# A change to a kernel

A Trainium2 kernel in raw Bass. Each change is traced through the code before it is run; then its result is given, and at the end why.

## The inputs

From the reference program:

~~~python
D_MODEL = 1024
BATCH = 1
SEQ = 256
DEPTH = 1
DEC_BATCH = 1
DEC_SEQ = 2048
PAST_LEN = 128
ATT_HEADS = 8
KV_HEADS = 2
HEAD_DIM = 64
GQA_GROUP = ATT_HEADS // KV_HEADS
ATT_W = ATT_HEADS * HEAD_DIM
WINDOW = 128
BLOCK = 128
N_BUCKETS = 32
MAX_DIST = 128
HY_CH = D_MODEL - ATT_W
SHORT_K = 3
FILTER_HIDDEN = 64
N_BANDS = 16
POS_DIM = 1 + 2 * N_BANDS
FAST_DECAY_PCT = 0.3
SLOW_DECAY_PCT = 1.5
DECAY_TARGET = 1e-2
IN_W = 3 * HY_CH + (ATT_HEADS + 2 * KV_HEADS) * HEAD_DIM
D_FF = -(-8 * D_MODEL // (3 * 256)) * 256
EPS = 1e-6
kernel_name = "hymba_style_hyena_window_gqa_encoder"
_drawn_inputs = setup_inputs
def setup_inputs(seed: int = 0) -> dict:
    key = jax.random.key(seed)
    ks = jax.random.split(key, 24)
    nrm = lambda k, shape, s: jax.random.normal(k, shape, jnp.float32) * s
    return {
        "x_prompt": nrm(ks[0], (BATCH, SEQ, D_MODEL), 1.0),
        "x_sample": nrm(ks[1], (DEC_BATCH, DEC_SEQ, D_MODEL), 1.0),
        "norm1": 1.0 + nrm(ks[2], (DEPTH, D_MODEL), 0.02),
        "w_in": nrm(ks[3], (DEPTH, D_MODEL, IN_W), D_MODEL ** -0.5),
        "conv_w": nrm(ks[4], (DEPTH, SHORT_K, 3 * HY_CH), SHORT_K ** -0.5),
        "conv_b": nrm(ks[5], (DEPTH, 3 * HY_CH), 0.02),
        "f_w1": nrm(ks[6], (DEPTH, POS_DIM, FILTER_HIDDEN), POS_DIM ** -0.5),
        "f_b1": nrm(ks[7], (DEPTH, FILTER_HIDDEN), 0.02),
        "f_freq": 1.0 + nrm(ks[8], (DEPTH, FILTER_HIDDEN), 0.02),
        "f_w2": nrm(ks[9], (DEPTH, FILTER_HIDDEN, FILTER_HIDDEN), FILTER_HIDDEN ** -0.5),
        "f_b2": nrm(ks[10], (DEPTH, FILTER_HIDDEN), 0.02),
        "f_w3": nrm(ks[11], (DEPTH, FILTER_HIDDEN, 2 * HY_CH), FILTER_HIDDEN ** -0.5),
        "hy_skip": nrm(ks[12], (DEPTH, HY_CH), 1.0),
        "q_gain": 1.0 + nrm(ks[13], (DEPTH, HEAD_DIM), 0.02),
        "k_gain": 1.0 + nrm(ks[14], (DEPTH, HEAD_DIM), 0.02),
        "sink": nrm(ks[15], (DEPTH, ATT_HEADS), 0.5),
        "rel_bias": nrm(ks[16], (N_BUCKETS, ATT_HEADS), 0.5),
        "hy_gain": 1.0 + nrm(ks[17], (DEPTH, HY_CH), 0.02),
        "at_gain": 1.0 + nrm(ks[18], (DEPTH, ATT_W), 0.02),
        "w_out": nrm(ks[19], (DEPTH, D_MODEL, D_MODEL), D_MODEL ** -0.5),
        "norm2": 1.0 + nrm(ks[20], (DEPTH, D_MODEL), 0.02),
        "w_gate_up": nrm(ks[21], (DEPTH, D_MODEL, 2 * D_FF), D_MODEL ** -0.5),
        "w_down": nrm(ks[22], (DEPTH, D_FF, D_MODEL), D_FF ** -0.5),
    }
def setup_inputs(seed=0):
    import zlib
    import numpy as np
    out = dict(_drawn_inputs(seed))
    spreads = {}
    factors = {'conv_b': 3.008,
     'f_b1': 3.137,
     'f_freq': 5.406,
     'f_b2': 2.736,
     'q_gain': 5.386,
     'k_gain': 5.625,
     'sink': 8.0,
     'hy_gain': 5.013,
     'at_gain': 5.449,
     'norm2': 5.226}
    for name, (base, spread) in spreads.items():
        noise = np.random.default_rng([zlib.crc32(name.encode()), seed]).standard_normal(out[name].shape)
        drawn = base * np.exp(spread * noise) if base else spread * noise
        out[name] = __import__('jax').numpy.asarray(drawn.astype(out[name].dtype))
    for name, factor in factors.items():
        out[name] = (out[name] * factor).astype(out[name].dtype)
    return out
~~~

## The kernel

This version passes the check below. Parts that the changes do not touch are left out, as marked.

~~~python
import math
from contextlib import ExitStack
import concourse.bass as bass
from concourse import mybir
P = 128
D = 1024
KT = D // P
LS, LP = 2048, 256
T = LS + LP
NTT = T // P
CH = 384
NCH = T // CH
HY = 512
CT = HY // P
HEADS, KVH, HD = 8, 2, 64
FF = 2816
FT = FF // P
N1, N2 = 128, 16
NOCT = P // 8
# ... lines 20 to 34 left out
class Room:
# ... lines 36 to 42 left out
    def sem(self, name):
        self.own.append(self.ctx.enter_context(self.nc.semaphore(f"{self.tag}_{name}")))
        return self.own[-1]
    def sems(self, name, n):
        return [self.sem(f"{name}{i}") for i in range(n)]
    def dma_sem(self, name):
        return self.nc.alloc_semaphore(f"{self.tag}_{name}")
# ... lines 50 to 79 left out
        self.nc, self.tag, self.end = nc, tag, base
# ... lines 81 to 85 left out
def front(nc, x, w_in, norm1, conv, gains, block_ones, ident_in, z, f_w1, f_w2, f_w3, f_cols, skip, decay, fwd, inv, p_fwd, p_inv, dft16,
          u_rows, y_rows, x0_dram, qk_dram, v_dram, f_dram, kp_dram, k_dram, a_dram, z_dram):
    NG, ROUNDS = 3, 6
    GT = NTT // NG
    WD = GT * P + 4
    HT = T // 2
    NU = 24
    def units_of(r):
        return 8 if r < NG else 10
    def first_unit(r):
        return 8 * r if r <= NG else 8 * NG + 10 * (r - NG)
# ... lines 97 to 109 stand in the diff
        return r % NG == NG - 1 and c == 1
    def kept(r, c):
# ... lines 112 to 118 stand in the diff
        return r % NG < NG - 1
    def turn_number(r, j):
        return 7 * r - (r >= NG) + j
# ... lines 122 to 127 left out
    def u_number(e):
        return 2 * (e // 4) + e % 4 - 2 if 2 <= e % 4 and e < 16 * NG else None
    def columns(n):
        if n < NU:
# ... lines 132 to 143 stand in the diff
        norm(1)
        weights(0)
        turn(0, 0)
        norm(2)
# ... lines 148 to 162 stand in the diff
                now[0] = event(r, i, 0)
                u_turn(now[0])
# ... lines 165 to 192 stand in the diff
        pass
    with ExitStack() as ctx:
# ... lines 195 to 204 left out
        ident = pr.sb("ident", [P, P])
        ones = pr.sb("ones", [P, P])
        cw = pr.sb("cw", [P, 3, CT, 4])
        gq = pr.sb("gq", [P, 2])
        stat = pr.sb("stat", [P, 2, 3])
        eps = pr.sb("eps", [P, 1])
        cx = pr.sb("cx", [P, 2, 2, CH + 2])
# ... lines 212 to 215 left out
        arg = fi.sb("arg", [64, T])
        turns = fi.sb("turns", [64, T])
        w3in = fi.sb("w3in", [P, 2, HY])
        w3hi = fi.sb("w3hi", [P, 2, HY], F32R)
        w3lo = fi.sb("w3lo", [P, 2, HY], F32R)
# ... lines 221 to 224 left out
        w3 = h
# ... lines 226 to 229 left out
        feat = fi.sb("feat", [P, NTT, P])
# ... lines 231 to 235 left out
        sa = fs.sb("a", [P, 2, 4, HY])
        sahi = fs.sb("ahi", [P, 2, 4, HY], F32R)
        salo = fs.sb("alo", [P, 2, 4, HY], F32R)
# ... lines 239 to 247 left out
        oc = qe.sb("oc", [P, 2, CH])
# ... lines 249 to 272 left out
        acc = r.ps("acc", [P, 2, 512])
# ... lines 274 to 280 stand in the diff
        raw_in, w_high, w_low = r.sems("raw_in", 2), r.sem("w_high"), r.sem("w_low")
# ... lines 282 to 288 stand in the diff
        hidden, phased, wrapped, waved = f.sem("hidden"), f.sem("phased"), f.sems("wrapped", 2), f.sem("waved")
        w3_sum, w3_high, w3_low = f.sem("w3_sum"), f.sem("w3_high"), f.sem("w3_low")
        feat_zero, feat_first = f.sem("feat_zero"), f.sem("feat_first")
        f_high, f_low, made, weighed, weighted = (f.sem(n) for n in ("f_high", "f_low", "made", "weighed", "weighted"))
        h_high, h_low = f.sem("h_high"), f.sem("h_low")
# ... lines 294 to 300 stand in the diff
        u_high, u_low, u_spectral, uo_re, uo_im = (y.sem(n) for n in ("u_high", "u_low", "u_spectral", "uo_re", "uo_im"))
        uo_stored, zo_stored, rows_stored = y.dma_sems("uo_stored", 2), y.dma_sems("zo_stored", 2), y.dma_sems("rows_stored", 2)
        ha_in, hk_in, ha_high, ha_low = y.sems("ha_in", 2), y.sems("hk_in", 2), y.sem("ha_high"), y.sem("ha_low")
        h_spectral, product, y_summed, y_high, y_low = (y.sem(n) for n in ("h_spectral", "product", "y_summed", "y_high", "y_low"))
        returned, z_copied = y.sem("returned"), y.sem("z_copied")
        z_in, z_high, z_low, itab_in = y.sems("z_in", 2), y.sem("z_high"), y.sem("z_low"), y.dma_sems("itab_in", 2)
        inverse_done, rows_copied = y.sem("inverse_done"), y.sem("rows_copied")
        mlp = gen[0:64, 0:3, 0:CH]
        NJ = NOCT + 2
        def thirds(tile64):
# ... lines 311 to 330 stand in the diff
                if t == 4:
                    wave_end(1, 1)
                made_step(t)
                yield
                weigh_step(t)
                yield
            for k in range(2):
                prompt(k)
                yield
            yield
            first_eighth()
# ... lines 342 to 350 stand in the diff
            first_u()
            yield
# ... lines 353 to 369 left out
        with nc.Block() as block:
            @block.sync
            def _(sp):
# ... lines 373 to 387 left out
                def turn(rd, j):
                    n = GT * rd + j + 5
                    if j < GT and n < ROUNDS * GT:
                        bring_x(n)
                def weights(n):
                    if n + 1 < first_unit(ROUNDS) and n:
                        bring_w(n + 1)
# ... lines 395 to 408 stand in the diff
                def store_rows(m):
                    tok, k = (GT * (m // 8) + 3 * (m % 2)) * P, m % 8 // 2
                    sp.wait_ge(u_copied, m + 1)
                    sp.dma_start(u_rows[tok:tok + CH, k * P:(k + 1) * P].rearrange("(j p) c -> p j c", p=P), ust[:, m % 2]).then_inc(u_stored[m % 2], 16)
# ... lines 413 to 419 left out
                def wave(half, layer):
                    if half == 0 and layer == 0:
                        sp.dma_start(skip_row[:].rearrange("o (k p) -> o k p", k=CT), skip_across, allow_slow_non_contiguous=True).then_inc(skip_in, 16)
                def made_step(t):
# ... lines 424 to 441 stand in the diff
                    src = u_samples[t] if t < N2 else u_rows[t * P:(t + 1) * P, :]
                    sp.dma_start(us[:, t % 2, :], src).then_inc(us_in[t % 2], 16)
                def first_u():
                    for s in range(2):
                        sp.wait_ge(u_stored[s], 16 * NU // 2)
# ... lines 447 to 487 left out
                        bring_z(t + 2)
# ... lines 489 to 497 stand in the diff
                bring_w(1)
                for dst, src in ((cw[:], conv), (gq[:], gains), (ones[:], block_ones)):
                    sp.dma_start(dst, src).then_inc(consts, 16)
                for dst, src in ((zt[:], z), (w1[:], f_w1), (w2[:], f_w2), (cols[:], f_cols), (w3in[0:64, 0], f_w3[:, 0:HY]),
                                 (w3in[0:64, 1], f_w3[:, HY:2 * HY]), (w3in[64:128, 1], f_w3[:, HY:2 * HY])):
                    sp.dma_start(dst, src).then_inc(f_consts, 16)
                for s in range(2):
# ... lines 505 to 516 stand in the diff
            def _(pool):
                def evict(rd, i, c):
                    if rd < NG and i % 2:
                        n = CH + 2 if split_chunk(rd, c) else CH
                        pool.wait_ge(hyena_out, hyena_number(rd, i, c) + 1)
# ... lines 522 to 534 stand in the diff
                    pool.tensor_tensor(a, part, a, ALU.add).then_inc(wrapped[1], 1)
                    pool.wait_ge(wrapped[1], n + 4)
                    pool.tensor_scalar(part, w, -TWO_PI_LO, None, ALU.mult).then_inc(wrapped[1], 1)
                    pool.wait_ge(wrapped[1], n + 5)
                    pool.tensor_tensor(a, part, a, ALU.add).then_inc(wrapped[1], 1)
# ... lines 540 to 555 left out
                def made_step(t):
# ... lines 557 to 560 left out
                def weigh_step(t):
                    if 2 <= t < N2 + 2:
                        store_part(2 * (t - 2))
                def prompt(k):
# ... lines 565 to 569 left out
                def store_k(t):
# ... lines 571 to 577 stand in the diff
                        bring_ut(0)
                        bring_ut(1)
                        pool.dma_start(ptable[:], p_fwd).then_inc(ptable_in, 16)
# ... lines 581 to 627 left out
                bring_table(1)
# ... lines 629 to 635 stand in the diff
            @block.tensor
            def _(pe):
# ... lines 638 to 643 left out
                def turn(rd, j):
                    n = GT * rd + j
                    pe.wait_ge(scaled, n + 1)
                    if rd > NG and j == 0:
                        pe.wait_ge(roots, 10 * (rd - NG))
                    for h in range(2):
                        bank_free(h)
                        for k in range(4):
                            last = pe.transpose(turned[:, h, k * P:(k + 1) * P], xs[:, n % 5, (4 * h + k) * P:(4 * h + k + 1) * P], ident[:])
                        last.then_inc(x_turned, 1)
                        turns_so_far[h] = 2 * turn_number(rd, j) + h + 1
# ... lines 655 to 666 left out
                def square_sums(m):
                    pe.wait_ge(squared, m + 1)
                    if m >= 2:
                        pe.wait_ge(roots, m - 1)
                    else:
                        bank_free(m)
                    pe.matmul(turned[:, m % 2, 0:CH], ones[:], sq[:, m % 2, :], start=True, stop=True).then_inc(sums, 1)
# ... lines 674 to 679 left out
                def first_half(rd, i, c):
# ... lines 681 to 687 left out
                    if e >= 2:
                        before = unit_of(e - 2)
                        if is_hyena(before[0], before[1]):
                            pe.wait_ge(hyena_out, hyena_number(*before) + 1)
                        else:
                            pe.wait_ge(other_out, other_number(*before) + 1)
# ... lines 694 to 702 stand in the diff
                        pe.wait_ge(f_consts, 16 * 7)
                    if layer:
# ... lines 705 to 722 left out
                def made_step(t):
# ... lines 724 to 735 left out
                def weigh_step(t):
                    if 2 <= t < N2 + 2:
                        transform(2 * (t - 2) + 1)
                def prompt(k):
                    pe.wait_ge(h_low, NTT)
                    for c in range(2):
                        pe.wait_ge((copied_a, copied_v)[c], 2 * N2 + k)
                        for n in range(2):
                            pe.wait_ge(table_in[n], 16 * (N2 // 2) + 32 * (k + 1))
                            o = slice(c * P, (c + 1) * P)
# ... lines 746 to 766 stand in the diff
                        pe.wait_ge(out_v, NOCT - 1 + t)
# ... lines 768 to 823 left out
                pe.wait_ge(ident_here, 16)
# ... lines 825 to 831 stand in the diff
                def norm(n):
                    act.wait_ge(x_in[n % 5], 16 * (n // 5 + 1))
                    if n:
                        act.wait_ge(summed, n)
                    if n >= 2:
                        act.wait_ge(scaled, n - 1)
                    act.activation(junk[:], xs[:, n % 5, :], ACT.Square, accum_out=stat[:, n % 2, 0:1]).then_inc(summed, 1)
                    act.wait_ge(summed, n + 1)
                    act.activation(stat[:, n % 2, 1:2], stat[:, n % 2, 0:1], ACT.Sqrt, scale=1.0 / D, bias=eps[:]).then_inc(rooted, 1)
# ... lines 841 to 845 left out
                def turn(rd, j):
                    q = turn_number(rd, j)
                    if rd and j < 2:
                        act.wait_ge(unit_done, 2 * first_unit(rd) - 1)
                        if j == 0 and rd != NG:
                            act.copy(xhi[:, :, 0:1], xhi[:, :, GT * P:GT * P + 1].bitcast(F32)).then_inc(edge_high, 1)
                    elif rd:
                        act.wait_ge(unit_done, 2 * first_unit(rd))
                    for h in range(2):
                        act.wait_ge(x_turned, 2 * q + h + 1)
                        got = turned[:, h, :].rearrange("p (k c) -> p k c", k=4)
                        if j == GT:
                            act.copy(xhi[:, 4 * h:4 * h + 4, GT * P + 1:GT * P + 2], got[:, :, 0:1]).then_inc(x_high, 1)
                        else:
                            act.copy(xhi[:, 4 * h:4 * h + 4, place(rd, j):place(rd, j) + P], got).then_inc(x_high, 1)
# ... lines 861 to 873 left out
                def evict(rd, i, c):
                    act.wait_ge(unit_done, event(rd, i, c) + 1)
                    if is_hyena(rd, i):
                        n = CH + 2 if split_chunk(rd, c) else CH
                        if rd < NG:
                            typ, k, m = i % 2, i // 2, 8 * rd + i // 2 * 2 + c
                            w, to = cw[:, typ, k, :], cx[:, typ, c, 0:n]
# ... lines 881 to 891 stand in the diff
                        return
                    m, j = query_number(rd, i, c), other_number(rd, i, c)
                    if j == 0:
# ... lines 895 to 901 stand in the diff
                    else:
                        dst = qc[:, m % 3, :]
                        if m >= 3:
                            act.wait_ge(normed, m - 2)
# ... lines 906 to 912 stand in the diff
                        act.activation(sq[:, m % 2, :], dst, ACT.Square).then_inc(squared, 1)
                    if 10 * (rd - NG) < m <= 10 * (rd - NG + 1):
                        root(m - 1)
                def wave(half, layer):
                    if half == 0 and layer == 0:
                        act.wait_ge(w3_sum, 4)
                        act.copy(w3hi[:], w3[:]).then_inc(w3_high, 1)
                def wave_end(half, layer):
                    n = 2 * layer + half
                    act.wait_ge(wrapped[half], (6 if half else 4) * (layer + 1))
                    a = half_of(arg, half)
                    if layer == 0:
                        act.activation(a, a, ACT.Sin).then_inc(waved, 1)
                        return
                    tiles = feat[0:64, NTT // 2 * half:NTT // 2 * (half + 1), :]
                    act.activation(tiles.rearrange("p a b -> p (a b)"), a, ACT.Sin).then_inc(waved, 1)
                    act.wait_ge(waved, n + 1)
                    act.wait_ge(feat_zero, 1)
                    t = N2 * half
                    act.copy(feat[64:128, t, 0:1], feat[0:64, t, 0:1]).then_inc(feat_first, 1)
                    act.wait_ge(feat_first, half + 1)
                    if half == 0:
                        feature_high(0)
# ... lines 936 to 944 left out
                def made_step(t):
# ... lines 946 to 954 left out
                def weigh_step(t):
                    if 2 <= t < N2 + 2:
# ... lines 957 to 972 stand in the diff
                    act.copy(sout[:, t % 2, 0, :], gen[:, 2 * (t % 2), :]).then_inc(out_a, 1)
                def u_part(t):
# ... lines 975 to 977 left out
                    act.copy(uhi[:, t % 2], us[:, t % 2]).then_inc(u_high, 1)
# ... lines 979 to 1023 left out
                def z_step(t):
                    if t + 1 < N2:
                        z_part(t + 1)
                    act.wait_ge(inverse_done, t + 1)
                    if t >= 2:
# ... lines 1029 to 1037 stand in the diff
                def norm(n):
                    if n == 0:
                        dve.wait_ge(gbc_in, 16)
                    dve.wait_ge(rooted, n + 1)
                    dve.reciprocal(stat[:, n % 2, 2:3], stat[:, n % 2, 1:2]).then_inc(inverted, 1)
                    dve.wait_ge(inverted, n + 1)
                    dve.scalar_tensor_tensor(xs[:, n % 5, :], xs[:, n % 5, :], stat[:, n % 2, 2:3], gbc[:], ALU.mult, ALU.mult).then_inc(scaled, 1)
# ... lines 1045 to 1047 left out
                def turn(rd, j):
# ... lines 1049 to 1068 left out
                def finish(m):
# ... lines 1070 to 1072 left out
                    if m >= 2:
                        dve.wait_ge(q_out[m % 2], 16 * (m // 2))
                    if m == 0:
                        dve.wait_ge(gain_ready, 1)
                    gain = gq[:, 1:2] if m % 10 >= 8 else gq[:, 0:1]
                    dve.scalar_tensor_tensor(oc[:, m % 2, :], qc[:, m % 3, :], gain, rt[:, m % 2, :], ALU.mult, ALU.mult).then_inc(normed, 1)
                def evict(rd, i, c):
# ... lines 1080 to 1086 stand in the diff
                        dve.wait_ge(tapped, j + 1)
                        dve.scalar_tensor_tensor(to, acc[:, c, 2:2 + n], w[:, 2:3], to, ALU.mult, ALU.add).then_inc(hyena_out, 1)
                    elif 10 * (rd - NG) < query_number(rd, i, c) <= 10 * (rd - NG + 1):
# ... lines 1090 to 1105 stand in the diff
                    if layer:
                        dve.wait_ge(waved, half + 1)
                    dve.tensor_scalar(thirds(a), mlp, cols[:, 2 * layer:2 * layer + 1], cols[:, 1:2], ALU.add, ALU.mult).then_inc(phased, 1)
                    if half:
                        return
                    dve.wait_ge(phased, n + 1)
# ... lines 1112 to 1117 stand in the diff
                    dve.scalar_tensor_tensor(a, w, -TWO_PI_LO, a, ALU.mult, ALU.add).then_inc(wrapped[0], 1)
                def wave_end(half, layer):
                    if half == 0 and layer:
                        feature_low(0)
# ... lines 1122 to 1129 left out
                def made_step(t):
# ... lines 1131 to 1134 left out
                def weigh_step(t):
# ... lines 1136 to 1138 left out
                    if t < NTT:
# ... lines 1140 to 1144 left out
                        if t % N2 == 0:
                            dve.wait_ge(skip_in, 16)
                            dve.wait_ge(weighed, t + 1)
                            dve.tensor_tensor(h[0:1, 0, :], h[0:1, 0, :], skip_row[:], ALU.add)
                        dve.tensor_tensor(h[:, 1, :], gen[:, 1, :], dec[:, t % 2, :], ALU.mult).then_inc(weighted, 1)
                    if 2 <= t < N2 + 2:
# ... lines 1151 to 1164 stand in the diff
                    dve.tensor_copy(sout[:, t % 2, 1, :], gen[:, 2 * (t % 2) + 1, :]).then_inc(out_v, 1)
                def u_part(t):
                    dve.wait_ge(u_high, t + 1)
                    dve.tensor_tensor(ulo[:, t % 2], us[:, t % 2], uhi[:, t % 2].bitcast(F32), ALU.subtract).then_inc(u_low, 1)
# ... lines 1169 to 1207 left out
                dve.memset(eps[:], EPS).then_inc(set_up, 1)
                for part in (xhi, xlo):
                    dve.memset(part[:, :, 0:1].bitcast(F32), 0.0).then_inc(set_up, 1)
# ... lines 1211 to 1217 stand in the diff
        r.clear()
def bias_rows(nc, rel_bias, onehot, flip, ident_in, qk_dram, v_dram, r_dram, bias, ks2, vs2):
    with ExitStack() as ctx:
# ... lines 1221 to 1226 left out
        ident = r.sb("ident", [P, P])
# ... lines 1228 to 1230 left out
        turn = r.ps("turn", [P, 2, 512])
# ... lines 1232 to 1291 left out
def attend(nc, sink, ident_in, qk_dram, bias, ks2, vs2, yt):
# ... lines 1293 to 1305 left out
    with ExitStack() as ctx:
        r = Room(nc, ctx, "at")
        ident = r.sb("ident", [P, P])
# ... lines 1309 to 1313 left out
        stat = r.sb("stat", [P, 2, 6, HEADS])
# ... lines 1315 to 1319 left out
        turn = r.ps("turn", [P, 2, 512])
# ... lines 1321 to 1325 left out
        turned, p_high, p_low, weighted, done = (r.sem(n) for n in ("turned", "p_high", "p_low", "weighted", "done"))
# ... lines 1327 to 1545 left out
        ident = r.sb("ident", [P, P])
# ... lines 1547 to 1549 left out
        stat = r.sb("stat", [P, 2, 4])
# ... lines 1551 to 1553 left out
        y_in, y_turned, gated = r.sems("y_in", 2), r.sem("y_turned"), r.sem("gated")
        consts, set_up, w_in, w_high, w_low = r.sem("consts"), r.sem("set_up"), r.sems("w_in", 4), r.sem("w_high"), r.sem("w_low")
# ... lines 1556 to 1595 left out
                def turn(t, s, b):
                    pe.wait_ge(y_in[s], 32 * b + 32)
                    at_least(pe, gated, t - 1)
                    for k in range(CT):
                        last = pe.transpose(back[:, s, k, :], yr[:, s, k * P:(k + 1) * P], ident[:])
                    last.then_inc(y_turned, 1)
# ... lines 1602 to 1687 left out
def feed_forward(nc, h_dram, norm2, w_gate_up, w_down, ident_in, y):
    G, GT = 3, NTT // 3
# ... lines 1690 to 1694 left out
        ident = r.sb("ident", [P, P])
        gbc = r.sb("gbc", [P, D])
        eps = r.sb("eps", [P, 1])
# ... lines 1698 to 1710 left out
        stat = r.sb("stat", [P, 2, 3])
# ... lines 1712 to 1714 left out
        consts, set_up = r.sem("consts"), r.sem("set_up")
# ... lines 1716 to 1719 left out
        hidden, bent, gated, a_high, a_low = (r.sem(n) for n in ("hidden", "bent", "gated", "a_high", "a_low"))
        lowered, added = r.sem("lowered"), r.sem("added")
        def groups(engine, tokens, tile_step, chunk_step, last_chunk, tile_step_first=True):
# ... lines 1723 to 1876 left out
                def norm(g, j):
                    n = GT * g + j
                    dve.wait_ge(rooted, n + 1)
                    dve.reciprocal(stat[:, j % 2, 2:3], stat[:, j % 2, 1:2]).then_inc(inverted, 1)
                    dve.wait_ge(inverted, n + 1)
                    dve.scalar_tensor_tensor(xs[:, j % 2, :], h[:, j, :], stat[:, j % 2, 2:3], gbc[:], ALU.mult, ALU.mult).then_inc(scaled, 1)
# ... lines 1883 to 1919 left out
    u_rows, y_rows, x0_dram = scratch(nc, "u_rows", (T, HY)), scratch(nc, "y_rows", (T, HY)), scratch(nc, "x0_dram", (CT, P, T))
    qk_dram, v_dram = scratch(nc, "qk_dram", (5, P, T)), scratch(nc, "v_dram", (P, T))
    f_dram, k_dram = scratch(nc, "f_dram", (N2, P, 4 * HY)), scratch(nc, "k_dram", (NOCT, P, 2 * HY))
# ... lines 1923 to 1970 left out
    turn = 2 * np.pi * np.outer(n2, n2) / N2
# ... lines 1972 to 2019 left out
~~~

## The check

Each version is built for the chip and then run in the instruction-level simulator with its race detector on. The run must end, and the outputs must be finite and agree with the reference within bounds. A version can fail by a data race, a semaphore race, a deadlock, NaN or inf, wrong values, a read of memory that it has not written, or a refusal by the build. The simulator fills memory that was never written with NaN and refuses most reads of bytes that still belong to an earlier tile.

## Change 1, to the kernel above

~~~diff
--- before.py
+++ after.py
@@ -97,13 +97,15 @@
     def event(r, i, c):
         return 2 * (first_unit(r) + i) + c
     def is_hyena(r, i):
-        return r < NG or i < CT
+        return r < NG or not 2 <= i < 8
+    def x0_tile(i):
+        return i if i < 2 else i - 6
     def hyena_number(r, i, c):
-        return event(r, i, c) if r < NG else 2 * NU + 2 * CT * (r - NG) + 2 * i + c
+        return event(r, i, c) if r < NG else 2 * NU + 2 * CT * (r - NG) + 2 * x0_tile(i) + c
     def other_number(r, i, c):
-        return 12 * (r - NG) + 2 * (i - CT) + c
+        return 12 * (r - NG) + 2 * (i - 2) + c
     def query_number(r, i, c):
-        return 10 * (r - NG) + 2 * (i - CT) + c
+        return 10 * (r - NG) + 2 * (i - 2) + c
     def window(r, c):
         return slice(CH * c, CH * c + CH + (4 if r % NG == NG - 1 and c else 2))
     def split_chunk(r, c):
@@ -112,7 +114,7 @@
         return [(0, P, 0), (P, CH, 1)] if split_chunk(r, c) else [(0, CH, 0)]
     def x0_stores(r, k, c):
         g = r - NG
-        return CT * g + k if c == 0 or g < NG - 1 else CT * g + 2 * k
+        return 2 * g + k // 2 if c == 0 or g < NG - 1 else 2 * g + k // 2 * 2
     def place(r, j):
         return 1 + j * P + (r % NG == NG - 1 and j >= 4)
     def peeks(r):
@@ -132,12 +134,12 @@
             i = n % 8
             return [((1 + i % 2) * HY + i // 2 * P, P, 0)]
         i = (n - NU) % 10
-        if i < CT:
-            return [(i * P, P, 0)]
-        if i < 2 * CT:
-            base = 3 * HY + (i - CT) * HD
+        if i < 2 or i >= 8:
+            return [(x0_tile(i) * P, P, 0)]
+        if i < 6:
+            base = 3 * HY + (i - 2) * HD
             return [(base, HD, 0), (base + 4 * HD, HD, HD)]
-        return [(3 * HY + (HEADS + 2 * (i - 2 * CT)) * HD, P, 0)]
+        return [(3 * HY + (HEADS + 2 * (i - 6)) * HD, P, 0)]
     def course(now, norm, weights, turn, u_turn, first_half, second_half, evict):
         UN = first_unit(ROUNDS)
         norm(0)
@@ -148,15 +150,20 @@
         turn(0, 1)
         norm(3)
         for r in range(ROUNDS):
+            end = units_of(r) - 1
             turn(r, 2)
-            turn(r, 3)
             if r:
                 evict(r - 1, units_of(r - 1) - 1, 1)
+                norm(GT * r + GT - 1)
                 yield
             else:
                 norm(GT - 2)
+            turn(r, 3)
+            if r:
+                yield
+            else:
+                norm(GT - 1)
             for i in range(units_of(r)):
-                last = i == units_of(r) - 1
                 n = first_unit(r) + i
                 if n + 1 < UN:
                     weights(n + 1)
@@ -165,28 +172,28 @@
                 first_half(r, i, 0)
                 if i == 0:
                     turn(r, 4)
-                    norm(GT * r + GT - 1)
                     if r < ROUNDS - 1:
                         norm(GT * r + GT)
                 yield
+                if i == 0:
+                    turn(r, 5)
                 second_half(r, i, 0)
                 evict(r, i, 0)
-                if i == 0:
-                    turn(r, 5)
-                    if peeks(r):
-                        turn(r, 6)
+                if i == 0 and peeks(r):
+                    turn(r, 6)
                 if 1 <= i <= 4 and r < ROUNDS - 1:
                     norm(GT * r + GT + i)
-                if last and r < ROUNDS - 1:
+                if i == end and r < ROUNDS - 1:
                     turn(r + 1, 0)
-                    turn(r + 1, 1)
                 yield
                 now[0] = event(r, i, 1)
                 u_turn(now[0])
                 first_half(r, i, 1)
+                if i == end and r < ROUNDS - 1:
+                    turn(r + 1, 1)
                 yield
                 second_half(r, i, 1)
-                if not (last and r < ROUNDS - 1):
+                if i < end or r == ROUNDS - 1:
                     evict(r, i, 1)
                     yield
     def nothing(*_):
@@ -274,7 +281,7 @@
         turned = r.ps("turned", [P, 2, 512])
         gen = r.ps("gen", [P, 4, 512])
         gbc_in, ident_here, consts = r.sem("gbc_in"), r.sem("ident_here"), r.sem("consts")
-        set_up, gain_ready, edge_high, edge_low = r.sem("set_up"), r.sem("gain_ready"), r.sem("edge_high"), r.sem("edge_low")
+        set_up, warm, gain_ready, edge_high, edge_low = r.sem("set_up"), r.sem("warm"), r.sem("gain_ready"), r.sem("edge_high"), r.sem("edge_low")
         x_in = r.sems("x_in", 5)
         summed, rooted, inverted, scaled = (r.sem(n) for n in ("summed", "rooted", "inverted", "scaled"))
         x_turned, x_high, x_low = r.sem("x_turned"), r.sem("x_high"), r.sem("x_low")
@@ -282,7 +289,7 @@
         unit_done, hyena_out, other_out = r.sem("unit_done"), r.sem("hyena_out"), r.sem("other_out")
         centred, tapped, gated = r.sem("centred"), r.sem("tapped"), r.sem("gated")
         u_turned, u_copied, u_stored = r.sem("u_turned"), r.sem("u_copied"), r.sems("u_stored", 2)
-        x0_out, q_out, v_out = r.sems("x0_out", 2), r.sems("q_out", 2), r.sems("v_out", 2)
+        x0_out, q_out, v_out = [r.sems("x0_out_a", 2), r.sems("x0_out_b", 2)], r.sems("q_out", 2), r.sems("v_out", 2)
         squared, sums, roots, recips, normed = (r.sem(n) for n in ("squared", "sums", "roots", "recips", "normed"))
         f = Room(nc, ctx, "fi")
         f_consts, skip_in = f.sem("f_consts"), f.sem("skip_in")
@@ -294,7 +301,7 @@
         dec_in, table_in = f.sems("dec_in", 2), f.dma_sems("table_in", 2)
         spectral, copied_a, copied_v = f.sem("spectral"), f.sem("copied_a"), f.sem("copied_v")
         stored = f.dma_sems("stored", 2)
-        g_in, a_in, a_high, a_low = f.dma_sem("g_in"), f.sems("a_in", 2), f.sem("a_high"), f.sem("a_low")
+        g_in, a_in, a_high, a_low = f.dma_sem("g_in"), f.sems("a_in", 4), f.sem("a_high"), f.sem("a_low")
         eighths, out_a, out_v, k_stored = f.sem("eighths"), f.sem("out_a"), f.sem("out_v"), f.dma_sems("k_stored", 2)
         y = Room(nc, ctx, "hy")
         us_in, ut_in, ptable_in, pinv_in = y.sems("us_in", 2), y.dma_sems("ut_in", 2), y.dma_sem("ptable_in"), y.dma_sem("pinv_in")
@@ -311,20 +318,26 @@
             return tile64.rearrange("p (a c) -> p a c", a=3)
         def half_of(tile64, half):
             return tile64[:, HT * half:HT * half + HT]
-        def side(now, wave, wave_end, made_step, weigh_step, prompt, first_eighth, eighth_a, eighth_b,
+        def side(now, wave, wave_mid, wave_end, made_step, weigh_step, prompt, first_eighth, eighth,
                  first_u, u_step, product_step, return_step, first_z, z_step):
+            while now[0] < 2:
+                yield
             wave(0, 0)
             yield
+            wave_mid(0, 0)
             wave(1, 0)
             yield
+            wave_mid(1, 0)
+            wave_end(0, 0)
             yield
-            wave_end(0, 0)
             wave(0, 1)
             yield
+            wave_mid(0, 1)
             yield
             wave_end(1, 0)
             wave(1, 1)
             yield
+            wave_mid(1, 1)
             wave_end(0, 1)
             yield
             for t in range(NTT + 1):
@@ -342,9 +355,10 @@
             yield
             yield
             for t in range(NOCT):
-                eighth_a(t)
+                eighth(t, 0)
                 yield
-                eighth_b(t)
+                eighth(t, 1)
+                yield
                 yield
             while now[0] < 2 * NU + 3:
                 yield
@@ -395,14 +409,15 @@
                 def store(rd, i, c):
                     g = rd - NG
                     to = CH * (2 * g + c)
-                    if i < CT:
+                    if is_hyena(rd, i):
+                        k = x0_tile(i)
                         sp.wait_ge(hyena_out, hyena_number(rd, i, c) + 1)
                         for a0, a1, o in kept(rd, c):
-                            sp.dma_start(x0_dram[i, :, to + a0:to + a1], cx[:, 0, c, a0 + o:a1 + o]).then_inc(x0_out[c], 16)
-                    elif i < units_of(rd) - 1:
+                            sp.dma_start(x0_dram[k, :, to + a0:to + a1], cx[:, k % 2, c, a0 + o:a1 + o]).then_inc(x0_out[k % 2][c], 16)
+                    elif i < 7:
                         m = query_number(rd, i, c)
                         sp.wait_ge(normed, m + 1)
-                        sp.dma_start(qk_dram[i - CT, :, to:to + CH], oc[:, m % 2, :]).then_inc(q_out[m % 2], 16)
+                        sp.dma_start(qk_dram[i - 2, :, to:to + CH], oc[:, m % 2, :]).then_inc(q_out[m % 2], 16)
                     else:
                         sp.wait_ge(other_out, other_number(rd, i, c) + 1)
                         sp.dma_start(v_dram[:, to:to + CH], vc[:, c, :]).then_inc(v_out[c], 16)
@@ -424,18 +439,20 @@
                     if 1 <= t < NTT - 1:
                         sp.wait_ge(weighted, t)
                         sp.dma_start(dec[:, (t + 1) % 2, :], decay[t + 1]).then_inc(dec_in[(t + 1) % 2], 16)
-                def bring_a(t):
-                    if t >= 2:
-                        sp.wait_ge(a_low, t - 1)
-                    sp.dma_start(sa[:, t % 2].rearrange("p q c -> p (q c)"), f_dram[:, 8 * t:8 * t + 8, :]).then_inc(a_in[t % 2], 16)
+                def bring_a(n):
+                    t, c = n // 2, n % 2
+                    if n >= 4:
+                        sp.wait_ge(a_low, n - 3)
+                    sp.dma_start(sa[:, t % 2, 2 * c:2 * c + 2].rearrange("p q c -> p (q c)"),
+                                 f_dram[:, 8 * t:8 * t + 8, 2 * HY * c:2 * HY * (c + 1)]).then_inc(a_in[n % 4], 16)
                 def first_eighth():
                     for s in range(2):
                         sp.wait_ge(stored[s], 16 * (N2 + 1))
-                    bring_a(0)
-                    bring_a(1)
-                def eighth_a(t):
-                    if t + 2 < NOCT:
-                        bring_a(t + 2)
+                    for n in range(4):
+                        bring_a(n)
+                def eighth(t, c):
+                    if 2 * t + c + 4 < 2 * NOCT:
+                        bring_a(2 * t + c + 4)
                 def bring_u(t):
                     if t >= 2:
                         sp.wait_ge(u_low, t - 1)
@@ -489,9 +506,9 @@
                 skip_across = skip.rearrange("p (o k) -> o k p", o=1)
                 u_samples = u_rows[0:LS].rearrange("(a b) c -> b a c", b=N2)
                 bring_x(0)
-                sp.dma_start(ident[:], ident_in).then_inc(ident_here, 16)
                 sp.dma_start(gbc[:], norm1.partition_broadcast(P)).then_inc(gbc_in, 16)
                 bring_x(1)
+                sp.dma_start(ident[:], ident_in).then_inc(ident_here, 16)
                 bring_w(0)
                 for n in range(2, 5):
                     bring_x(n)
@@ -505,12 +522,13 @@
                     sp.dma_start(dec[:, s, :], decay[s]).then_inc(dec_in[s], 16)
                 now = [0]
                 woven(course(now, nothing, weights, turn, nothing, nothing, second_half, nothing),
-                      side(now, wave, nothing, made_step, nothing, nothing, first_eighth, eighth_a, nothing,
+                      side(now, wave, nothing, nothing, made_step, nothing, nothing, first_eighth, eighth,
                            first_u, u_step, product_step, return_step, first_z, z_step))
                 for c in range(2):
                     store(ROUNDS - 1, units_of(ROUNDS - 1) - 1, c)
                 for c in range(2):
-                    sp.wait_ge(x0_out[c], 16 * x0_stores(ROUNDS - 1, CT, c))
+                    for s in range(2):
+                        sp.wait_ge(x0_out[s][c], 16 * x0_stores(ROUNDS - 1, CT, c))
                     sp.wait_ge(q_out[c], 16 * 15)
                     sp.wait_ge(v_out[c], 16 * NG)
             @block.gpsimd
@@ -522,13 +540,26 @@
                         pool.tensor_tensor(cx[:, 1, c, 0:n], cx[:, 0, c, 0:n], cx[:, 1, c, 0:n], ALU.mult).then_inc(gated, 1)
                 def wave(half, layer):
                     if half == 0:
+                        if layer == 0:
+                            pool.wait_ge(f_consts, 16 * 7)
+                            pool.tensor_tensor(w3[0:64, 0, :], w3in[0:64, 0, :], w3in[0:64, 1, :], ALU.add).then_inc(w3_sum, 1)
+                            pool.tensor_tensor(w3[0:64, 1, :], w3in[0:64, 0, :], w3in[0:64, 1, :], ALU.subtract).then_inc(w3_sum, 1)
+                            pool.tensor_scalar(w3[64:128, 0, :], w3in[64:128, 1, :], -1.0, None, ALU.mult).then_inc(w3_sum, 1)
+                            pool.tensor_copy(w3[64:128, 1, :], w3in[64:128, 1, :]).then_inc(w3_sum, 1)
+                            pool.wait_ge(w3_sum, 4)
+                            pool.memset(feat[64:128], 0.0).then_inc(feat_zero, 1)
+                            pool.wait_ge(feat_zero, 1)
                         return
                     n, a, w = 6 * layer, half_of(arg, 1), half_of(turns, 1)
-                    part = feat[0:64, NTT // 2:NTT, :].rearrange("p a b -> p (a b)")
                     pool.wait_ge(phased, 2 * layer + 2)
                     pool.tensor_scalar(w, a, 0.15915494309189535, ROUNDER, ALU.mult, ALU.add).then_inc(wrapped[1], 1)
                     pool.wait_ge(wrapped[1], n + 1)
                     pool.tensor_scalar(w, w, -ROUNDER, None, ALU.add).then_inc(wrapped[1], 1)
+                def wave_mid(half, layer):
+                    if half == 0:
+                        return
+                    n, a, w = 6 * layer, half_of(arg, 1), half_of(turns, 1)
+                    part = feat[0:64, NTT // 2:NTT, :].rearrange("p a b -> p (a b)")
                     pool.wait_ge(wrapped[1], n + 2)
                     pool.tensor_scalar(part, w, -TWO_PI_HI, None, ALU.mult).then_inc(wrapped[1], 1)
                     pool.wait_ge(wrapped[1], n + 3)
@@ -571,7 +602,9 @@
                     pool.wait_ge(out_a, t + 1)
                     pool.wait_ge(out_v, t + 1)
                     pool.dma_start(k_dram[t], sout[:, t % 2].rearrange("p a c -> p (a c)")).then_inc(k_stored[t % 2], 16)
-                def eighth_a(t):
+                def eighth(t, c):
+                    if c:
+                        return
                     if t:
                         store_k(t - 1)
                     if t == 2:
@@ -629,7 +662,7 @@
                 pool.dma_start(g16[:], dft16).then_inc(g_in, 16)
                 now = [0]
                 woven(course(now, nothing, nothing, nothing, nothing, nothing, nothing, evict),
-                      side(now, wave, nothing, made_step, weigh_step, prompt, nothing, eighth_a, nothing,
+                      side(now, wave, wave_mid, nothing, made_step, weigh_step, prompt, nothing, eighth,
                            first_u, u_step, product_step, return_step, first_z, z_step))
                 for s in range(2):
                     pool.wait_ge(rows_stored[s], 8 * N2)
@@ -694,9 +727,8 @@
                     half_chunk(rd, i, c, range(4))
                 def second_half(rd, i, c):
                     half_chunk(rd, i, c, range(4, KT)).then_inc(unit_done, 1)
-                    if rd >= NG and (i > CT or i == CT and c):
-                        if query_number(rd, i, c) <= 10 * (rd - NG + 1):
-                            square_sums(query_number(rd, i, c) - 1)
+                    if rd >= NG and 2 <= i < 8 and 10 * (rd - NG) < query_number(rd, i, c) <= 10 * (rd - NG + 1):
+                        square_sums(query_number(rd, i, c) - 1)
                 def wave(half, layer):
                     n = 2 * layer + half
                     if n == 0:
@@ -746,21 +778,16 @@
                             last = triple(pe, gen[:, 2 + c, :], (table[:, n, 0, o], table[:, n, 1, o]), (hhi[:, n, c], hlo[:, n, c]), n == 0, n == 1)
                         last.then_inc(spectral, 1)
                 def eighth(t, c):
+                    if t == 0:
+                        pe.wait_ge(g_in, 16)
+                        pe.wait_ge(weighted, NTT)
+                        pe.wait_ge((copied_a, copied_v)[c], 2 * N2 + 2)
                     if t >= 2:
                         pe.wait_ge((out_a, out_v)[c], t - 1)
-                    if t == 0:
-                        pe.wait_ge((copied_a, copied_v)[c], 2 * N2 + 2)
+                    pe.wait_ge(a_low, 2 * t + c + 1)
                     for n, (m, q) in enumerate((((0, 0), (2, 1)), ((1, 2), (0, 3)))[c]):
                         last = triple(pe, gen[:, 2 * (t % 2) + c, :], (g16[:, m, 0], g16[:, m, 1]), (sahi[:, t % 2, q], salo[:, t % 2, q]), n == 0, n == 1)
                     last.then_inc(eighths, 1)
-                def eighth_a(t):
-                    if t == 0:
-                        pe.wait_ge(g_in, 16)
-                        pe.wait_ge(weighted, NTT)
-                    pe.wait_ge(a_low, t + 1)
-                    eighth(t, 0)
-                def eighth_b(t):
-                    eighth(t, 1)
                 def u_step(t):
                     if t < 2:
                         pe.wait_ge(out_a, NOCT - 1 + t)
@@ -825,7 +852,7 @@
                 pe.wait_ge(set_up, 5)
                 now = [0]
                 woven(course(now, nothing, nothing, turn, u_turn, first_half, second_half, nothing),
-                      side(now, wave, nothing, made_step, weigh_step, prompt, nothing, eighth_a, eighth_b,
+                      side(now, wave, nothing, nothing, made_step, weigh_step, prompt, nothing, eighth,
                            nothing, u_step, product_step, return_step, nothing, z_step))
             @block.scalar
             def _(act):
@@ -881,11 +908,12 @@
                             if m >= 2:
                                 act.wait_ge((gated, u_turned)[typ], m - 1)
                         else:
-                            w, to = cw[:, 2, i, :], cx[:, 0, c, 0:n]
-                            if rd == NG and i == 0:
-                                act.wait_ge(gated, NU)
+                            k = x0_tile(i)
+                            w, to = cw[:, 2, k, :], cx[:, k % 2, c, 0:n]
+                            if rd == NG and k < 2:
+                                act.wait_ge((gated, u_turned)[k], NU)
                             else:
-                                act.wait_ge(x0_out[c], 16 * x0_stores(rd, i, c))
+                                act.wait_ge(x0_out[k % 2][c], 16 * x0_stores(rd, k, c))
                         if rd == 0 and i == 0:
                             act.wait_ge(consts, 16 * 3)
                         act.activation(to, acc[:, c, 1:1 + n], ACT.Identity, bias=w[:, 3:4], scale=w[:, 1:2]).then_inc(centred, 1)
@@ -895,7 +923,7 @@
                         for s in range(2):
                             act.wait_ge(k_stored[s], 8 * NOCT)
                         act.wait_ge(eighths, 2 * NOCT)
-                    if i == units_of(rd) - 1:
+                    if i == 7:
                         dst = vc[:, c, :]
                         if rd > NG:
                             act.wait_ge(v_out[c], 16 * (rd - NG))
@@ -906,7 +934,7 @@
                     for a0, a1, o in kept(rd, c):
                         last = act.copy(dst[:, a0:a1], acc[:, c, 1 + a0 + o:1 + a1 + o])
                     last.then_inc(other_out, 1)
-                    if i < units_of(rd) - 1:
+                    if i < 7:
                         act.wait_ge(other_out, j + 1)
                         if m >= 2:
                             act.wait_ge(sums, m - 1)
@@ -957,16 +985,20 @@
                         part_out(2 * (t - 2) + 1)
                 def prompt(k):
                     part_out(2 * N2 + k)
-                def eighth_high(t):
-                    act.wait_ge(a_in[t % 2], 16 * (t // 2) + 16)
-                    if t >= 2:
-                        act.wait_ge(eighths, 2 * (t - 1))
-                    act.copy(sahi[:, t % 2], sa[:, t % 2]).then_inc(a_high, 1)
+                def eighth_high(n):
+                    act.wait_ge(a_in[n % 4], 16 * (n // 4) + 16)
+                    if n >= 4:
+                        act.wait_ge(eighths, n - 3)
+                    o = slice(n % 2 * 2, n % 2 * 2 + 2)
+                    act.copy(sahi[:, n // 2 % 2, o], sa[:, n // 2 % 2, o]).then_inc(a_high, 1)
                 def first_eighth():
                     eighth_high(0)
-                def eighth_a(t):
+                    eighth_high(1)
+                def eighth(t, c):
                     if t + 1 < NOCT:
-                        eighth_high(t + 1)
+                        eighth_high(2 * t + c + 2)
+                    if c:
+                        return
                     act.wait_ge(eighths, 2 * t + 1)
                     if t >= 2:
                         act.wait_ge(k_stored[t % 2], 16 * (t // 2))
@@ -1029,9 +1061,11 @@
                         act.wait_ge(rows_stored[t % 2], 16 * (t // 2))
                     act.copy(rows[:, t % 2, :], gen[:, t % 4, :]).then_inc(rows_copied, 1)
                 act.wait_ge(set_up, 1)
+                act.activation(stat[:, 1, 1:2], eps[:], ACT.Sqrt).then_inc(warm, 1)
+                act.wait_ge(warm, 1)
                 now = [0]
                 woven(course(now, norm, weights, turn, u_turn, nothing, nothing, evict),
-                      side(now, wave, wave_end, made_step, weigh_step, prompt, first_eighth, eighth_a, nothing,
+                      side(now, wave, nothing, wave_end, made_step, weigh_step, prompt, first_eighth, eighth,
                            first_u, u_step, product_step, return_step, first_z, z_step))
             @block.vector
             def _(dve):
@@ -1080,7 +1114,7 @@
                     if is_hyena(rd, i):
                         j = hyena_number(rd, i, c)
                         n = CH + 2 if split_chunk(rd, c) else CH
-                        typ, k, at = (i % 2, i // 2, i % 2) if rd < NG else (2, i, 0)
+                        typ, k, at = (i % 2, i // 2, i % 2) if rd < NG else (2, x0_tile(i), x0_tile(i) % 2)
                         w, to = cw[:, typ, k, :], cx[:, at, c, 0:n]
                         dve.wait_ge(centred, j + 1)
                         dve.scalar_tensor_tensor(to, acc[:, c, 0:n], w[:, 0:1], to, ALU.mult, ALU.add).then_inc(tapped, 1)
@@ -1090,16 +1124,8 @@
                         finish(query_number(rd, i, c) - 1)
                 def wave(half, layer):
                     if half == 0 and layer == 0:
-                        dve.wait_ge(f_consts, 16 * 7)
-                        dve.tensor_tensor(w3[0:64, 0, :], w3in[0:64, 0, :], w3in[0:64, 1, :], ALU.add).then_inc(w3_sum, 1)
-                        dve.tensor_tensor(w3[0:64, 1, :], w3in[0:64, 0, :], w3in[0:64, 1, :], ALU.subtract).then_inc(w3_sum, 1)
-                        dve.tensor_scalar(w3[64:128, 0, :], w3in[64:128, 1, :], -1.0, None, ALU.mult).then_inc(w3_sum, 1)
-                        dve.tensor_copy(w3[64:128, 1, :], w3in[64:128, 1, :]).then_inc(w3_sum, 1)
-                        dve.memset(feat[64:128], 0.0).then_inc(feat_zero, 1)
                         dve.wait_ge(consts, 16 * 3)
                         dve.tensor_scalar(gq[:, 0:1], gq[:, 0:1], HD ** -0.5, None, ALU.mult).then_inc(gain_ready, 1)
-                        dve.wait_ge(w3_high, 1)
-                        dve.tensor_tensor(w3lo[:], w3[:], w3hi[:].bitcast(F32), ALU.subtract).then_inc(w3_low, 1)
                     n = 2 * layer + half
                     dve.wait_ge(hidden, n + 1)
                     a, w = half_of(arg, half), half_of(turns, half)
@@ -1112,6 +1138,13 @@
                     dve.tensor_scalar(w, a, 0.15915494309189535, ROUNDER, ALU.mult, ALU.add).then_inc(wrapped[0], 1)
                     dve.wait_ge(wrapped[0], 4 * layer + 1)
                     dve.tensor_scalar(w, w, -ROUNDER, None, ALU.add).then_inc(wrapped[0], 1)
+                def wave_mid(half, layer):
+                    if half:
+                        return
+                    a, w = half_of(arg, 0), half_of(turns, 0)
+                    if layer:
+                        dve.wait_ge(w3_high, 1)
+                        dve.tensor_tensor(w3lo[:], w3[:], w3hi[:].bitcast(F32), ALU.subtract).then_inc(w3_low, 1)
                     dve.wait_ge(wrapped[0], 4 * layer + 2)
                     dve.scalar_tensor_tensor(a, w, -TWO_PI_HI, a, ALU.mult, ALU.add).then_inc(wrapped[0], 1)
                     dve.wait_ge(wrapped[0], 4 * layer + 3)
@@ -1151,14 +1184,18 @@
                         part_out(2 * (t - 2) + 1)
                 def prompt(k):
                     part_out(2 * N2 + k)
-                def eighth_low(t):
-                    dve.wait_ge(a_high, t + 1)
-                    dve.tensor_tensor(salo[:, t % 2], sa[:, t % 2], sahi[:, t % 2].bitcast(F32), ALU.subtract).then_inc(a_low, 1)
+                def eighth_low(n):
+                    s, o = n // 2 % 2, slice(n % 2 * 2, n % 2 * 2 + 2)
+                    dve.wait_ge(a_high, n + 1)
+                    dve.tensor_tensor(salo[:, s, o], sa[:, s, o], sahi[:, s, o].bitcast(F32), ALU.subtract).then_inc(a_low, 1)
                 def first_eighth():
                     eighth_low(0)
-                def eighth_b(t):
+                    eighth_low(1)
+                def eighth(t, c):
                     if t + 1 < NOCT:
-                        eighth_low(t + 1)
+                        eighth_low(2 * t + c + 2)
+                    if c == 0:
+                        return
                     dve.wait_ge(eighths, 2 * t + 2)
                     if t >= 2:
                         dve.wait_ge(k_stored[t % 2], 16 * (t // 2))
@@ -1211,7 +1248,7 @@
                     dve.memset(part[:, :, WD - 2:WD].bitcast(F32), 0.0).then_inc(set_up, 1)
                 now = [0]
                 woven(course(now, norm, weights, turn, nothing, nothing, nothing, evict),
-                      side(now, wave, wave_end, made_step, weigh_step, prompt, first_eighth, nothing, eighth_b,
+                      side(now, wave, wave_mid, wave_end, made_step, weigh_step, prompt, first_eighth, eighth,
                            first_u, u_step, product_step, return_step, first_z, z_step))
         r.own.extend(f.own)
         r.own.extend(y.own)
~~~

### Trace

1. The hunks in order.
- Numbering helpers: x0 units become i = 0, 1, 8, 9, with q/k units at 2 to 6 and v at 7; `hyena_number`, `other_number`, `query_number`.
- `x0_stores`: counts per parity of k.
- `columns`: weight columns of the moved units.
- `course`: turns 1, 3 and 5 and `norm(GT*r+GT-1)` move; one more yield per round after round 0.
- Semaphores: `warm`, `x0_out` 2x2, `a_in` 4.
- `side`: gate `now[0] < 2`, `wave_mid`, `eighth(t, c)` with one more yield per t.
- Sync: x0 stores from `cx[:, k % 2, c]`, half-size `bring_a`, ident DMA later, final waits.
- Pool: w3 sums, feat memset, split wrap.
- PE: `square_sums` condition, `eighth` waits.
- ACT: x0 evict, `i == 7`, `eighth_high(n)`, warm Sqrt.
- DVE: evict slot, w3lo moved to `wave_mid`, `eighth_low(n)`.

2. Numbering. With g = rd-3, x0 units give 48+8g+2k+c: i=0,1 give 48..51, i=8,9 give 52..55, and round 4 starts at 56. `other_number` for i=2..7 gives 0..11. Queries i=2..6 give 0..9; i=7, c=0 gives 10, which `10*(rd-NG) < m <= 10*(rd-NG+1)` admits for root, finish and square_sums of 9; i=7, c=1 gives 11 and is excluded, as is i=2, c=0 of the next round. Columns: i=8 gives 2*P; i=2..5 the q pairs; i=6 base 3*HY+8*64; i=7 base 3*HY+10*64. `m%10 >= 8` is i=6, so the k gain still matches. All counts rise in issue order.

3. x0 slots. Per parity and c, a round stores 2 tiles. g=1, k=0 waits 16*2; g=0, k=2 waits 16*1. At g=2, c=1 each tile is two DMAs: k=0 waits 4, k=2 waits 4+2=6, the final count is 4+4=8; c=0 ends at 6. All agree with the stores. Is `cx[:, 1, c]` free at its first x0 write? It held the product that PE transposes; ACT waits `u_turned` 24 for k=1 and `gated` 24 for k=0. Can `u_turned` 24 stall? The body of `u_turn` is left out; `first_u` waits all rows stored once `now` is 51, so the last transpose is at event 51 or before. It precedes `first_half(3,1,1)`, which needs event 49 evicted, not event 50. ACT evicting event 50 can therefore wait for it.

4. Norms and turns. Order is norm 0,1,2,3, then 4, 5 in round 0; norm 6 at i=0; 7..10 at i=1..4; 11 at the start of round 1: sequential. Norm 11 needs x tile slot 11%5=1, freed by tile 6, whose `turn(1,0)` precedes it; norm 5 needs tile 0, turned. `turn(r,5)` needs norm 6r+5, one or two steps earlier. Turn order inside a round stays 0..6, so `turn_number` holds.

5. Do the moved turns overwrite columns being read? `turn(r+1,1)` writes 129..256 while PE reads c=1 from column 384; ACT waits `unit_done` 2*first_unit-1, meaning c=0 is done. `turn(r,5)` writes from 641 while second_half(r,0,0) reads 0..385. `turn(r,3)` supplies column 385 and still precedes first_half(r,0,0). PE order at a last unit is turn 0, u_turn, first_half, turn 1; ACT order is turn 0, u_turn, turn 1. The same order on both ends gives no cycle; `bank_free` itself is left out.

6. `square_sums(m)` for m>=2 waits `roots` m-1 in place of `bank_free`, so could it overwrite a turn's bank? In round 4 the first one is at i=2, c=1. It waits `squared` 11, from ACT's evict of i=2, c=0, behind ACT's turns. PE's c=1 halves already need turn 5 or 6 in both xhi and xlo, so DVE has read the bank, provided the left-out x_low wait covers that window. The next round's turn 0 waits `roots` 10g+10, met at i=7, c=0.

7. Does ACT wait for its own later work? Evict(3,2,0) has j==0, waits `k_stored` 128 each and `eighths` 32, and is now at event 52 instead of 56. `woven` is left out; the count takes one step each. Course yields: round 0 has 31, rounds 1 and 2 have 33 each, total 97. Round 3 opens with steps 98, 99; unit 0 is 100..103, unit 1 is 104..107, and evict(3,2,0) is step 109. Side: the gate opens at step 5 (unit 1), waves take 5..11, the 19 t-trips 12..49, prompts 50, 51, first_eighth 53, eighth(0,0) 55, each t three steps, so eighth(15,1) is step 101. `first_u` follows event 51, step 106. All eighths precede step 109 even with the added yields. The last `store_k(15)` is on Pool in left-out lines; Pool has no evict work at rd>=3 to block it.

8. Eighth halves. c=0 uses q 0,1; c=1 uses q 2,3, matching `2*c:2*c+2` and `2*HY*c`. Piece n: DMA into a_in[n%4], ACT waits 16*(n//4)+16 and `eighths` n-3, the matmul that used piece n-4. DVE waits `a_high` n+1. Sync waits `a_low` n-3 before rewriting the staging. PE waits `a_low` 2t+c+1. First trip: pieces 0..3 brought, 0 and 1 split. Middle, t=7, c=1: PE waits 16, piece 15; ACT splits 17 after `eighths` 14. Last: n=31 brought at t=13, c=1 and split at t=14, c=1. Banks: eighth(0,c) waits `weighted` and copied 34, which also frees banks 2 and 3 for t=1; later trips wait out_a/out_v t-1. No cycle.

9. w3 on Pool. It waits `f_consts` 112, seven DMAs. All operands are SBUF, legal for Pool. ACT waits `w3_sum` 4, DVE waits `w3_high` before w3lo, which also orders later DVE writes of h. DVE lost its f_consts wait but reads `cols` after `hidden`, and PE waited f_consts first. Feat's zero rows are read by ACT after `feat_zero`; DVE's residual follows ACT's high part. At step 5 Pool has no evict pending, its first odd unit being step 6, so ACT's `w3_sum` wait ends. PE's `n == 0` branch waits only f_consts, so moving w3lo to step 9 creates no cycle there.

10. Split waves. wrapped[0]: 2 in wave, 2 in mid, 4 per layer; wrapped[1]: 2+4=6. Steps: end(0,0) at 7 after mid(0,0) at 6; DVE wave(0,1) at 8 needs `waved` 1; end(1,0) at 10 after Pool mid at 7; end(0,1) at 11 after mid at 9; end(1,1) at t=4. Waved order stays 1,2,3,4.

11. Warm Sqrt reads eps after `set_up` 1, the eps memset, and writes `stat[:,1,1:2]`; `warm` is waited before norm(1) rewrites it. Ident is still waited by `ident_here`. Five new semaphores against the 256 on the core, of which some are reserved: the printed front names are near 130.

12. Nothing printed breaks. The riskiest new access is the x0 write into `cx[:, 1, c]`, closed by `(gated, u_turned)[k], NU`, with `16 * x0_stores(rd, k, c)` for later tiles; the order for the `eighths` wait is step 109 against 101. Residual risk is in the left-out wait on `x_low`, in `bank_free` and in `woven`. The forecast is a pass.

Verdict before the run: it passes the check (chance of passing: 80 in 100).

### Result

The version passed the check. It also gave the right result on a Trainium2 chip.

## Why change 1 passed

A near version failed with a data race:

~~~text
RaceCondition: Serialization hazard (Pool instruction with Q7 core 0 writing SBUF partitions 64-79 then Pool instruction with Q7 core 4 writing SBUF partitions 64-79): the earlier instruction is Pool instruction #13 and engine Pool is only synchronized with Pool instructions through #12 when the current instruction issues; two Q7 cores both reading, or both writing, the same 16 SBUF partitions at the same time can corrupt data and hang the Pool engine (seen on trn2 hardware). Make the Pool engine wait for the earlier instruction's completion before it issues the current one.
Earlier instruction:
[cut]
~~~

From that version to this one:

~~~diff
--- before.py
+++ after.py
@@ -547,5 +547,7 @@
                             pool.tensor_scalar(w3[64:128, 0, :], w3in[64:128, 1, :], -1.0, None, ALU.mult).then_inc(w3_sum, 1)
                             pool.tensor_copy(w3[64:128, 1, :], w3in[64:128, 1, :]).then_inc(w3_sum, 1)
+                            pool.wait_ge(w3_sum, 4)
                             pool.memset(feat[64:128], 0.0).then_inc(feat_zero, 1)
+                            pool.wait_ge(feat_zero, 1)
                         return
                     n, a, w = 6 * layer, half_of(arg, 1), half_of(turns, 1)
~~~

The easiest place to break was the work that change 1 moves from `dve` to `pool`. On Pool, `pool.memset(feat[64:128], 0.0)` starts at partition 64, so Q7 core 0 writes partitions 64-79. A later full-height instruction such as the gated product into `cx[:, 1, c, 0:n]` starts at partition 0, so core 4 writes partitions 64-79. The buffers differ, but two cores may meet on the same partitions.

`pool.wait_ge(feat_zero, 1)` keeps this right: Pool issues nothing later until the memset has completed. `pool.wait_ge(w3_sum, 4)` does the same for the four w3 instructions before it.

The near version lacks exactly these two waits. Its message has core 0 and then core 4 writing partitions 64-79, with Pool synchronized only through #12 and not #13. The pair is not named. It is likely the memset and then the gated product, because the w3 work is already ordered through ACT's `w3_sum` wait and DVE's `hyena_out`, while the memset is not. Before the change the memset ran on DVE, so Pool had no such start-64 write there.

The deciding rule comes from the message. The Trainium skill's page on the GPSIMD engine supports its basis: consecutive Pool instructions are not a barrier between Q7 cores.

The trace in hindsight. One detail is false: step 4 puts `norm(6r+5)` one or two steps before `turn(r, 5)`. In round 0 it is one step, but in later rounds it is three, as step 7's own count shows for round 3 (the norm at 98, the turn at 101). The order is the same, so nothing rests on it. The forecast was right, but the deciding hazard was not tested. Step 9 checked the moved Pool block for operand legality, for ACT's `feat_zero` wait and for cycles. It never asked whether Pool waits for its own start-64 writes before a start-0 write, so the two Pool waits went unexplained. Step 12 named the x0 write into `cx[:, 1, c]` as the riskiest; the wait on `(gated, u_turned)[k], NU` does close it. Step 109 against 101 is a separate order, that of ACT's `eighths` wait in evict(3,2,0) against `eighth(15, 1)`.

Steps 3, 6, 7 and 12 rested partly on left-out lines: `u_turn`, `bank_free`, the `x_low` wait and `woven`. The semaphore total near 130 in step 11 is an estimate. The pass settles those doubts for the checked run, and the chip gave the right result as well.

To carry over. When instructions that start at partition 64 move to Pool beside full-height Pool work starting at 0, map each Q7 core from the operand's start partition and find a Pool wait on the earlier instruction's completion, even where the buffers differ.
